# A change to a kernel

A Trainium2 kernel in raw Bass. Each change is traced through the code before it is run; then its result is given, and at the end why.

## The inputs

From the reference program:

~~~python
D_MODEL = 1024
BATCH = 1
SEQ = 256
DEPTH = 2
MIX_WIDTH = D_MODEL
A_HEADS = 8
A_HEAD_DIM = 64
IDX_HEADS = 8
IDX_DIM = 64
TOPK_MAX = 256
Q_BLOCK = 128
B_HEADS = 4
B_KEY_DIM = 64
B_VAL_DIM = 128
GATE_RANK = 16
GATE_TAU = 16.0
CHUNK = 64
D_FF = 2816
N_EXPERTS = 8
TOP_K_EXPERTS = 2
MOE_BLOCK = 256
N_DENSE = (DEPTH + 1) // 2
N_MOE = DEPTH // 2
DN_ALPHA = (2 * DEPTH) ** 0.25
DN_BETA = (8 * DEPTH) ** -0.25
NORM_EPS = 1e-5
A_Q_W = A_HEADS * A_HEAD_DIM
A_K_W = A_HEAD_DIM
A_V_W = A_HEAD_DIM
I_Q_W = IDX_HEADS * IDX_DIM
I_K_W = IDX_DIM
I_W_W = IDX_HEADS
B_Q_W = B_HEADS * B_KEY_DIM
B_K_W = B_HEADS * B_KEY_DIM
B_V_W = B_HEADS * B_VAL_DIM
B_G_W = B_HEADS * B_VAL_DIM
B_A_W = GATE_RANK
SEG_WIDTHS = (A_Q_W, A_K_W, A_V_W, I_Q_W, I_K_W, I_W_W, B_Q_W, B_K_W, B_V_W, B_G_W, B_A_W)
VALUE_SEGS = (2, 8)
PROJ_WIDTH = A_Q_W + A_K_W + A_V_W + I_Q_W + I_K_W + I_W_W + B_Q_W + B_K_W + B_V_W + B_G_W + B_A_W
kernel_name = 'hybrid_dsa_gla_deepnorm_moe'
def setup_inputs(seed: int = 0) -> dict:
    key = jax.random.key(seed)
    ks = jax.random.split(key, 20)
    f32 = jnp.float32
    nrm = lambda k, shape: jax.random.normal(k, shape, f32)
    col_scale = jnp.concatenate([
        jnp.full((w,), DN_BETA if i in VALUE_SEGS else 1.0, f32) for i, w in enumerate(SEG_WIDTHS)])
    return {
        'x': nrm(ks[0], (BATCH, SEQ, D_MODEL)),
        'c': nrm(ks[1], (BATCH, D_MODEL)),
        'w_in': nrm(ks[2], (DEPTH, D_MODEL, PROJ_WIDTH)) * (D_MODEL ** -0.5) * col_scale,
        'w_a2': nrm(ks[3], (DEPTH, GATE_RANK, B_HEADS * B_KEY_DIM)) * (GATE_RANK ** -0.5),
        'b_a': 0.1 * nrm(ks[4], (DEPTH, B_HEADS * B_KEY_DIM)),
        'gla_norm_g': 1.0 + 0.1 * nrm(ks[5], (DEPTH, B_VAL_DIM)),
        'w_out': nrm(ks[6], (DEPTH, MIX_WIDTH, D_MODEL)) * (MIX_WIDTH ** -0.5) * DN_BETA,
        'w_mod': nrm(ks[7], (DEPTH, D_MODEL, 6 * D_MODEL)) * (D_MODEL ** -0.5) * 0.1,
        'b_mod': 0.01 * nrm(ks[8], (DEPTH, 6 * D_MODEL)),
        'ln_g': 1.0 + 0.1 * nrm(ks[9], (DEPTH, 2, D_MODEL)),
        'ln_b': 0.02 * nrm(ks[10], (DEPTH, 2, D_MODEL)),
        'ffn_w_gate': nrm(ks[11], (N_DENSE, D_MODEL, D_FF)) * (D_MODEL ** -0.5),
        'ffn_w_up': nrm(ks[12], (N_DENSE, D_MODEL, D_FF)) * (D_MODEL ** -0.5),
        'ffn_w_down': nrm(ks[13], (N_DENSE, D_FF, D_MODEL)) * (D_FF ** -0.5) * DN_BETA,
        'w_router': nrm(ks[14], (N_MOE, D_MODEL, N_EXPERTS)) * (D_MODEL ** -0.5),
        'b_router': 0.01 * nrm(ks[15], (N_MOE, N_EXPERTS)),
        'moe_w_gate': nrm(ks[16], (N_MOE, N_EXPERTS, D_MODEL, D_FF)) * (D_MODEL ** -0.5),
        'moe_w_up': nrm(ks[17], (N_MOE, N_EXPERTS, D_MODEL, D_FF)) * (D_MODEL ** -0.5),
        'moe_w_down': nrm(ks[18], (N_MOE, N_EXPERTS, D_FF, D_MODEL)) * (D_FF ** -0.5) * DN_BETA,
    }
def setup_inputs(seed=0):
    import zlib
    import numpy as np
    out = dict(_drawn_inputs(seed))
    spreads = {}
    factors = {'b_a': 4.067, 'b_mod': 2.701, 'b_router': 21.744}
    for name, (base, spread) in spreads.items():
        noise = np.random.default_rng([zlib.crc32(name.encode()), seed]).standard_normal(out[name].shape)
        drawn = base * np.exp(spread * noise) if base else spread * noise
        out[name] = __import__('jax').numpy.asarray(drawn.astype(out[name].dtype))
    for name, factor in factors.items():
        out[name] = (out[name] * factor).astype(out[name].dtype)
    return out
~~~

## The kernel

This version passes the check below. Parts that the changes do not touch are left out, as marked.

~~~python
from contextlib import ExitStack
import concourse.bass as bass
from concourse import mybir
F32 = mybir.dt.float32
F32R = mybir.dt.float32r
I32 = mybir.dt.int32
ALU = mybir.AluOpType
ACT = mybir.ActivationFunctionType
AX = mybir.AxisListType
P = 128
D = 1024
KT = D // P
T = 256
TT = T // P
DEPTH = 2
# ... lines 16 to 28 left out
WMAX = 1024
NRAW = 14
# ... lines 31 to 34 left out
PER_EXPERT, FIRST = 35, 8
# ... lines 36 to 53 left out
NIN = len(W_IN_UNITS)
W_OUT_ORDER = (0, 2, 1, 3)
NU = NIN + len(W_OUT_ORDER)
PLAIN = 2
NSPLIT = NU - PLAIN
KW = 200
MODS = [(0, 2), (0, 3), (0, 4), (1, 0), (1, 1), (1, 3), (1, 4), (0, 5), (1, 2), (1, 5)]
FIRST_MOD = 2
# ... lines 62 to 68 stand in the diff
X_AFTER = (9, 11)
HF0, HF1, YC0, YC1, X0 = range(5)
NROWBUF = X0 + 8
# ... lines 72 to 78 stand in the diff
YT_BANK, YT_PAIR = (6, 7, 0, 3), (2, 3, 0, 1)
HEAD_GROUPS = [(0, range(p, 8, 2), 128) for p in range(2)] + [(1, range(g + p, g + p + 4, 2), 256) for g in (0, 4) for p in range(2)]
NG = len(HEAD_GROUPS)
def hybrid_decoder(nc, x, c, w_in, w_a2, b_a, gla_norm_g, w_out, w_mod, b_mod, ln_g, ln_b,
                   ffn_w_gate, ffn_w_up, ffn_w_down, w_router, b_router,
                   moe_w_gate, moe_w_up, moe_w_down, out):
    ctx = ExitStack()
    with ctx:
# ... lines 87 to 130 left out
        modT = place("modT", [P, DEPTH * 48])
# ... lines 132 to 154 left out
        over = top[0]
# ... lines 156 to 164 left out
        d10_H = place("d10_H", [P, 2, D], F32R, at=over - 24 * 1024)
        d10_L = place("d10_L", [P, 2, D], F32R, at=over - 16 * 1024)
        hidT10_H = place("hidT10_H", [P, 2, 2, P], F32R, at=over + 24 * 1024)
        hidT10_L = place("hidT10_L", [P, 2, 2, P], F32R, at=over + 26 * 1024)
# ... lines 169 to 171 left out
        top[0] = over
# ... lines 173 to 219 left out
        spare_at = top[0]
        mod_first = place("mod_first", [P, KT, 2 * D], at=over)
        top[0] = spare_at
        mod_acc = [place(f"mod_acc{i}", [P, D]) for i in range(2)]
        c_wide = [place("c_wide0", [P, 4, 32], at=stage_at + 512), place("c_wide1", [P, 4, 32])]
        assert top[0] <= 229344, top[0]
        mod_row = [[place(f"mod_row{l}_{i}", [P, D], at=at) for i, at in enumerate(
            [hfull_at, hfull_at + 4096, ycat_at, ycat_at + 4096] + [over + (32 if l else 48) * 1024 + 4096 * j for j in range(4 if l else 8)]
            + [over + 56 * 1024, over + 60 * 1024, over + 64 * 1024] * l)]
            for l in range(DEPTH)]
        u_at = [over - 48 * 1024, over - 40 * 1024, over - 8 * 1024, hidT_at]
        uh_at = [over - 32 * 1024, over - 24 * 1024, over - 16 * 1024]
        u_raw = [place(f"u_raw{i}", [P, KT, UNITC], at=at) for i, at in enumerate(u_at)]
        u_low = [place(f"u_low{i}", [P, KT, UNITC], F32R, at=at) for i, at in enumerate(u_at)]
        u_high = [place(f"u_high{i}", [P, KT, UNITC], F32R, at=at) for i, at in enumerate(uh_at)]
        raw_at = [over + 8192 * i for i in (0, 1, 2, 3, 6, 7, 8, 9, -6, -5, -4, -3, -2, -1)]
        assert over + 80 * 1024 <= end
        raw_w = [place(f"raw_w{i}", [P, 2, WMAX], at=raw_at[i]) for i in range(NRAW)]
        one_P = place("one_P", [P, TT, SLOTS], at=over + 40 * 1024)
# ... lines 239 to 242 left out
        x_rows = place("x_rows", [P, GROUPS, 256], at=hTL_at + 4096)
        last_G = place("last_G", [P, TT, GROUPS, P], at=rows_at)
        gate3_half = place("gate3_half", [P, 512], at=hfull_at + 6144)
        back = [[place(f"back{t}_{j}", [P, D], at=over + (32 + 8 * t + 4 * j) * 1024) for j in range(2)] for t in range(TT)]
        last_S = place("last_S", [P, GROUPS, T], at=hTH_at)
# ... lines 248 to 254 stand in the diff
        for name in """const c_ld x_ld stage_ld stage2_ld small_ld rows_ld wa2_ld pads stageT cols_rd cact mod_sum row_ps ik row_rd mod_ps modT x_ln xT_ps hfull hT_H hT_L
            brow_ld gn_ld wH wL proj evac idx_ps relu idxacc dve_chain act_chain pool_chain z_ps az decay
            qe ke kx_e kfac_rd gla_in hfull_a lnm wo at_ps at_sb at_msk o_ps ssq rms lg_ps lg_sb nmax pexp pt_ps pt_sb pv_ps ycat
            yT_ps yT_H yT_L mv rstd x_n g3 stored
            f_guH f_guL f_gu f_silu f_hid f_t f_tH f_tL f_dH f_dL f_d
# ... lines 260 to 267 left out
        m_ld = [sem(f"s_m_ld{i}") for i in range(NRAW)]
# ... lines 269 to 272 left out
        def row_landed(n):
            return 16 + 16 * sum(ROW_BUF[i] == ROW_BUF[n] for i in range(n + 1))
        def rows_done(n):
            return n - sum(i < n for i in PE_ROWS)
        def row_before(n):
            return max((i for i in range(n) if ROW_BUF[i] == ROW_BUF[n]), default=None)
# ... lines 279 to 296 left out
        def unit_landed(l, u):
            return 16 * sum(len(unit_parts(i, v)) for i in range(l + 1) for v in range(NU)
                            if v % 4 == u % 4 and (i < l or v <= u))
        def landed(first, g, ends):
            total = 0
            for i in range(first, g + 1, NRAW):
                n = i - FIRST
# ... lines 304 to 307 left out
        def slot_landed(pr, n, ends):
            g = FIRST + n
            return pr * landed(g, g + PER_PAIR - NRAW, False) + landed(g % NRAW, g, ends)
        @block.sync
        def _(sp):
            for i, (a, k) in enumerate(FIRST_ROWS):
# ... lines 314 to 319 left out
            def load_mod_rows(*rows):
                for n in rows:
                    m, l, a, k = MOD_ROWS[n]
                    mix = int(n >= ROWS_MIX1)
                    before = row_before(n)
                    if before in PE_ROWS:
                        sp.wait_ge(s["row_ps"], 1)
                    elif before is not None:
                        sp.wait_ge(s["row_rd"], rows_done(before + 1))
                    if n == 0:
                        sp.wait_ge(s["mod_ps"], 1)
                    if n in (6, 66):
                        sp.wait_ge(s["proj"], mix * NU + U_KEYS + 1)
                    if n in (12, 72):
                        sp.wait_ge(s["pv_ps"], 2 * mix + 2)
                    if n in (9, 69):
                        sp.wait_ge(s["at_ps"], 3 * mix + 3)
                    if n == 14:
                        sp.wait_ge(s["pv_ps"], 2)
                    if n == 74:
                        sp.wait_ge(s["yT_L"], 8)
                    if n == ROWS_DENSE:
                        sp.wait_ge(s["hT_L"], 4)
                        sp.wait_ge(s["f_gu"], 2)
                        sp.wait_ge(s["x_ln"], 2)
                    if n == ROWS_MIX1:
                        sp.wait_ge(s["x_ln"], 4)
                    sp.dma_start(mod_row[mix][ROW_BUF[n]][:], w_mod[l, k * P:(k + 1) * P, a * D:(a + 1) * D])\
                        .then_inc(row_ld[ROW_BUF[n]], 16)
            def unit_load(l, u):
                if u >= 4:
                    sp.wait_ge(s["proj"], l * NU + u - 3)
                elif l:
                    if u < 2:
                        sp.wait_ge(s["f_guL"], 2 * (STEPS - 2))
                    elif u == 2:
                        sp.wait_ge(s["f_gu"], 2 * (STEPS - 1))
                    else:
                        sp.wait_ge(s["f_d"], 4 * STEPS)
                for src, at in unit_parts(l, u):
                    sp.dma_start(u_raw[u % 4][:, :, at:at + src.shape[-1]], src.rearrange("(k p) f -> p k f", p=P))\
                        .then_inc(w_ld[u % 4], 16)
            rows_after_unit = ({3: (0, 1), 4: (2, 3), 5: (4, 5), 8: (6, 7), 9: (8, 9, 10, 11), 15: (12, 13)},
                               {5: (64, 65), 8: (66, 67), 9: (68, 69, 70, 71), 15: (72, 73)})
            def mixer_loads(l):
                for u in range(NU):
                    unit_load(l, u)
                    load_mod_rows(*rows_after_unit[l].get(u, ()))
            mixer_loads(0)
            def dense_gu(q):
                if q == 0:
                    sp.wait_ge(s["yT_L"], 4)
                elif q == 1:
                    sp.wait_ge(s["proj"], NU)
                elif q == 2:
                    sp.wait_ge(s["row_rd"], 16)
                    sp.wait_ge(s["row_ps"], 1)
# ... lines 377 to 383 left out
            load_mod_rows(*range(14, ROWS_DENSE))
            dense_gu(0)
            dense_gu(1)
            for q in range(STEPS):
                if 1 <= q < STEPS - 1:
                    dense_gu(q + 1)
                if q >= 2:
                    sp.wait_ge(s["f_dL"], 2 * (q - 1))
                sp.dma_start(raw_d[q % 2][:], ffn_w_down[0, q * FC:(q + 1) * FC, :].rearrange("(k p) f -> p k f", p=P))\
                    .then_inc(f_ld["d"][q % 2], 16)
                load_mod_rows(*step_rows(q))
            mixer_loads(1)
            load_mod_rows(*range(74, len(MOD_ROWS)))
            mg, mu, md = moe_w_gate[0], moe_w_up[0], moe_w_down[0]
            sp.wait_ge(s["yT_L"], 8)
# ... lines 399 to 407 stand in the diff
                    sp.dma_start(raw_w[i][:, 1, 0:CHUNK_W[c]], mu[e, :, f].rearrange("(p b) f -> b p f", b=KT)[k]).then_inc(m_ld[i], 16)
            def load_down(e, pr, n, c):
                for a in (1, 0, *range(2, TILES[c] // 2)):
                    i = (FIRST + n + a) % NRAW
# ... lines 412 to 414 left out
                    sp.dma_start(raw_w[i][:].rearrange("p j d -> p (j d)"),
                                 md[e, first:first + 256, :].rearrange("(p j) d -> p (j d)", j=2)).then_inc(m_ld[i], 16)
            def expert_loads(e, pr, par, following):
                n = par * PER_EXPERT
                for cc in (1, 2, 3):
                    if cc < 3:
                        load_gate_up(e, pr, n + GU_AT[cc], cc)
                    elif following is not None:
                        load_gate_up(following, pr, n + GU_AT[cc], 0)
                    load_down(e, pr, n + DOWN_AT[cc - 1] - (KT if cc == 3 and following is None else 0), cc - 1)
# ... lines 425 to 431 stand in the diff
                pair_loads(pair, pair, pair * 2 + 2)
            sp.wait_ge(s["npass"], 1)
            npass = sp.value_load(npass_i[0:1, 0:1], min_val=1, max_val=PASSES)
            n_last = sp.value_load(npass_i[0:1, 1:2], min_val=LAST1, max_val=LAST2)
# ... lines 436 to 446 left out
        def _(pool):
# ... lines 448 to 485 left out
            def norm_power(ph):
                for t in range(TT):
                    pool.wait_ge(s["mv"], ph * TT + t + 1)
                    link(pool.tensor_scalar(veps[:, t:t + 1], mv[:, t, 1:2], EPS, None, ALU.add))
                    rows = pool.tensor_tensor(rstd[:, t:t + 1], veps[:, t:t + 1], half_neg[:, 0:1], ALU.pow)
# ... lines 491 to 528 left out
            gate_bias(1, 5, gate3_row)
# ... lines 530 to 548 left out
        def _(act):
# ... lines 550 to 556 left out
            A(c_act[:], c_col[:], ACT.Silu).then_inc(s["cact"], 1)
            def conv_unit(l, u):
                act.wait_ge(w_ld[u % 4], unit_landed(l, u))
                if u >= PLAIN + 3:
                    act.wait_ge(s["proj"], l * NU + u - 2)
                elif l:
                    act.wait_ge(s["f_gu"], 2 * (STEPS - 1))
                dst, src = u_high[(u - PLAIN) % 3], u_raw[u % 4]
                if u == U_KEYS:
                    A(dst[:, :, 0:P], src[:, :, 0:P], ACT.Copy).then_inc(s["wH"], 1)
                else:
                    A(dst[:], src[:], ACT.Copy).then_inc(s["wH"], 1)
            def evacuate(l, u):
                b = bank[4 + u % 2]
                act.wait_ge(s["proj"], l * NU + u + 1)
                two = b[:].rearrange("p (a t) -> p a t", a=2)
                if u in (U_IQ0, U_IQ1):
                    v = u - U_IQ0
                    last = A(iqT[:, 2 * v:2 * v + 2, :], two, ACT.Copy, scale=SQ)
                elif u in (U_AQ0, U_AQ1):
                    v = u - U_AQ0
                    last = A(aqT[:, 2 * v:2 * v + 2, :], two, ACT.Copy, scale=SQ)
                elif u == U_KEYS:
                    A(ikP[0:64, 0, :], b[64:128, 0:T], ACT.Copy)
                    A(ikP[64:128, 1, :], b[64:128, 0:T], ACT.Copy)
                    own = b[:, T:T + 144].rearrange("p (t h) -> p t h", t=2)
                    A(iw[:], own[:, :, 0:8], ACT.Copy, scale=8 ** -0.5).then_inc(s["ik"], 1)
                    A(akP[0:64, 0, :], b[0:64, 0:T], ACT.Copy)
                    A(akP[64:128, 1, :], b[0:64, 0:T], ACT.Copy)
                    last = A(av[:], own[:, :, 8:72], ACT.Copy)
                elif u == U_BQ:
                    last = A(bqT[:], two, ACT.Copy, scale=SQ)
                elif u == U_BK:
                    last = A(bkT[:], two, ACT.Copy)
                elif u == U_BA:
                    last = A(baT[:], b[:, 0:T], ACT.Copy)
                elif u in (U_BV0, U_BV1):
                    v = u - U_BV0
                    last = A(bv[:, :, v * 256:v * 256 + 256], two, ACT.Copy)
# ... lines 596 to 598 left out
                last.then_inc(s["evac"], 1)
            def high_of_tokens(ph):
                for h in ((1, 0) if ph else (0, 1)):
                    if ph and h:
                        act.wait_ge(s["hfull_a"], ph * KT)
# ... lines 604 to 614 stand in the diff
                    for kt in range(4, KT):
                        A(hfull[:, kt, t * P:(t + 1) * P], b[:, (kt - 4) * P:(kt - 3) * P], ACT.Identity,
                          scale=ln_mod[:, ph, 0, kt:kt + 1], bias=ln_mod[:, ph, 1, kt:kt + 1]).then_inc(s["hfull_a"], 1)
            def decay_in(l):
                act.wait_ge(s["z_ps"], l + 1)
# ... lines 620 to 641 left out
            def prob_copy(l, g):
                act.wait_ge(s["pt_ps"], l * NG + g + 1)
                dst = pT0[:, 4 * g:4 * g + 4, :] if g < 2 else pT1[:, 4 * (g - 2):4 * (g - 2) + 4, :]
                A(dst, bank[PT_BANK[g]][:].rearrange("p (a b) -> p a b", a=4), ACT.Copy).then_inc(s["pt_sb"], 1)
            def mixer(l):
# ... lines 647 to 664 left out
                if l == 0:
                    act.wait_ge(s["stageT"], 2)
                    for j in range(2):
                        A(c_wide[j][:], c_act[:, 4 * j:4 * j + 4].unsqueeze(2).broadcast_to([P, 4, 32]), ACT.Copy, scale=1.0 / 32).then_inc(s["cact"], 1)
# ... lines 669 to 674 left out
                A(at_sb[:, 2, :], bank[2][:], ACT.Copy).then_inc(s["at_sb"], 1)
# ... lines 676 to 697 left out
                act.wait_ge(s["row_rd"], rows_done(68) if l else 8)
# ... lines 699 to 701 left out
                for i, b in enumerate(YT_BANK):
                    act.wait_ge(s["yT_ps"], 4 * l + i + 1)
                    k = 2 * YT_PAIR[i]
                    A(hT_H[:, k:k + 2, :], bank[b][:].rearrange("p (a t) -> p a t", a=2), ACT.Copy).then_inc(s["yT_H"], 1)
                    if i == 1:
# ... lines 707 to 716 stand in the diff
                if q == 1:
                    act.wait_ge(s["proj"], NU)
                else:
                    act.wait_ge(s["f_gu"], 2 * (q - 1))
                for i, k in enumerate("gu"):
                    act.wait_ge(f_ld[k][2 if q == 2 else b], 16 if q == 2 else 16 * (q // 2 + q % 2))
                    A(gu_H[b][:, :, i * FC:(i + 1) * FC], gate_up_in(q)[i], ACT.Copy).then_inc(s["f_guH"], 1)
            normalise(0)
            high_of_tokens(1)
            def dense_conv_d(q, dst):
                act.wait_ge(f_ld["d"][q % 2], 16 * (q // 2 + 1))
                for j in range(2):
                    if 1 <= q < STEPS - 1:
                        act.wait_ge(s["f_d"], 4 * q)
                    A(dst[:, j, :], raw_d[q % 2][:, j, :], ACT.Copy).then_inc(s["f_dH"], 1)
            def hidden_high(t, b, dst):
                A(dst[:, t], bank[b][:, 0:256].rearrange("p (a t) -> p a t", a=2), ACT.Copy).then_inc(s["f_tH"], 1)
# ... lines 734 to 763 left out
            def silu_chunk(pr, par, cc):
                E, w = pr * 2 + par, HALF[cc % 3]
                act.wait_ge(s["m_used"], pr * PER_PAIR + (FIRST + par * PER_EXPERT + GU_AT[cc] + KT if cc else KT) + FREE)
# ... lines 767 to 771 left out
            def expert_rows(E, pr, n):
                act.wait_ge(s["m_used"], pr * PER_PAIR + FIRST + n + FREE)
                act.wait_ge(s["y_kept"], E * 16 + 16)
                for g in range(GROUPS):
                    for h in range(2):
                        last = A(y_sum[32 * g:32 * g + 32, h * 512:h * 512 + 512], bank[3 + g][64 * h:64 * h + 32, :], ACT.Copy)
# ... lines 778 to 785 left out
            act.wait_ge(s["proj"], 2 * NU)
            normalise(2)
            for i, (t, h) in enumerate(XB_ORDER):
                act.wait_ge(s["xb_ps"], i + 1)
                A(xb[t][:, h * 512:(h + 1) * 512], bank[XB[t][h]][:], ACT.Copy).then_inc(s["xsplit"], 1)
# ... lines 791 to 794 left out
            def act_expert(pr, par, ends):
# ... lines 796 to 799 left out
                silu_chunk(pr, par, 1)
                if ends:
                    act.wait_ge(s["y_kept"], E * 16 + 32)
                    A(tick[:, 3:4], tick[:, 0:1], ACT.Copy).then_inc(s["y_all"], 1)
                silu_chunk(pr, par, 2)
                if not ends:
                    silu_chunk(pr, par, 3)
            act.wait_ge(s["npass"], 1)
            n_last = act.value_load(npass_i[0:1, 1:2], min_val=LAST1, max_val=LAST2)
            with act.Fori(0, n_last) as pr:
                act_expert(pr, 0, False)
                act_expert(pr, 1, False)
            act_expert(n_last, 0, False)
            act.wait_ge(s["modT"], 11)
            act_expert(n_last, 1, True)
            for h in range(2):
                p = slice(64 * h, 64 * h + 64)
                A(gate3_half[p, :], gate3_row[p, h * 512:(h + 1) * 512], ACT.Copy).then_inc(s["g3"], 1)
            act.wait_ge(s["m_st"], 1)
            A(last_S[:, 0:2, :], bank[6][:].rearrange("p (g t) -> p g t", g=2), ACT.Copy)
            A(last_S[:, 2, :], bank[7][:, 0:T], ACT.Copy).then_inc(s["m_S"], 1)
        @block.tensor
        def _(pe):
            mm = nc.tensor.matmul
            def mm4(out_ap, lhsT, rhs, start, stop):
                for q in range(4):
                    p = slice(32 * q, 32 * q + 32)
                    last = mm(out_ap[p], lhsT[:, p], rhs, start=start, stop=stop)
# ... lines 828 to 849 left out
            def gate_sum(m, banks):
                for h, b in enumerate(banks):
                    last = mm(bank[b][:], ones[:, 0:P], mod_acc[m % 2][:, h * 512:(h + 1) * 512], start=True, stop=True)
                last.then_inc(s["mod_ps"], 1)
# ... lines 854 to 869 left out
            def project(l, u, between=None):
                b = bank[4 + u % 2]
                if u < PLAIN:
                    pe.wait_ge(w_ld[u % 4], unit_landed(l, u))
                    if l and u == U_BQ:
                        for t in range(TT):
                            tok = slice(t * P, (t + 1) * P)
                            for ct in range(2):
                                for kt in KT_ORDER:
                                    if ct == 0:
                                        token_tile(2 * l, t, kt)
                                    last = mm(b[:, ct * T + t * P:ct * T + (t + 1) * P], u_raw[u % 4][:, kt, ct * P:(ct + 1) * P],
# ... lines 882 to 884 left out
                    elif u == U_BA:
                        for kt in range(KT):
                            q = kt % 4 * BLK
                            last = mm(b[q:q + BLK, 0:T], u_raw[u % 4][:, kt, 0:BLK], hfull[:, kt, :], start=(kt < 4), stop=(kt >= 4))
                    else:
                        for ct in range(2):
                            for kt in range(KT):
                                if ct == 0:
                                    pe.wait_ge(s["hfull"], kt + 1)
                                last = mm(b[:, ct * T:(ct + 1) * T], u_raw[u % 4][:, kt, ct * P:(ct + 1) * P], hfull[:, kt, :],
                                          start=(kt == 0), stop=(kt == KT - 1))
                    last.then_inc(s["proj"], 1)
# ... lines 897 to 910 left out
                else:
# ... lines 912 to 915 left out
                                       hT_H[:, kt, :], hT_L[:, kt, :], kt == 0, kt == KT - 1)
                    if u == U_KEYS:
                        for t in range(TT):
                            for kt in range(KT):
# ... lines 920 to 935 stand in the diff
                u, v = NIN + i, W_OUT_ORDER[i]
                pe.wait_ge(s["wL"], l * NSPLIT + u - PLAIN + 1)
                WH, WL = u_high[(u - PLAIN) % 3], u_low[u % 4]
                for t in tiles:
# ... lines 940 to 943 left out
                if kts[-1] == 3:
                    last.then_inc(s["proj" if t else "wo"], 1)
            def head_products(l, lhsT, rhs, groups, free, signal):
                for k in groups:
# ... lines 948 to 950 left out
                    for i, h in enumerate(heads):
                        for p in range(2):
                            half = slice(64 * p, 64 * p + 64)
                            last = mm(bank[k % 4 + p][:, i * keys:(i + 1) * keys], lhsT[half, h // 2, t * P:(t + 1) * P],
# ... lines 955 to 970 left out
            def mixer(l):
# ... lines 972 to 977 left out
                for pr in range(2):
                    last = mm(bank[6][:, pr * T:(pr + 1) * T], wa2[:, pr * P:(pr + 1) * P], baT[:], start=True, stop=True)
# ... lines 980 to 994 left out
                for pr in range(2):
                    last = mm(bank[2][:, pr * T:(pr + 1) * T], kx[:, pr, :], qxP[:, pr, :, :].rearrange("p a b -> p (a b)"),
# ... lines 997 to 1015 left out
                for h in range(B_HEADS):
                    e = slice(h * B_DV, (h + 1) * B_DV)
                    last = mm(bank[6][:, e], at_sb[:, 0, e], bv[:, 0, e], start=True, stop=True)
                last.then_inc(s["o_ps"], 1)
                for h in range(B_HEADS):
                    e = slice(h * B_DV, (h + 1) * B_DV)
                    mm(bank[7][:, e], at_sb[:, 1, e], bv[:, 1, e], start=True, stop=False)
                    last = mm(bank[7][:, e], at_sb[:, 2, e], bv[:, 0, e], start=False, stop=True)
# ... lines 1024 to 1053 left out
                pe.wait_ge(s["row_rd"], rows_done(72) if l else 8)
                gate_sum(10 if l else 2, (1, 2))
                for t in range(TT):
                    for i in (2, 3):
                        project_out(l, i, range(4, 8), (t,))
                        project_out(l, i, range(0, 4), (t,))
                        if l == 0 and t == 0 and i == 2:
# ... lines 1061 to 1073 stand in the diff
                return last
            def hidden_transposes(t, b):
                for j in range(2):
                    last = nc.tensor.transpose(b[:, j * P:(j + 1) * P], hid[:, t, j * P:(j + 1) * P], ident[:])
                return last
# ... lines 1079 to 1087 left out
            def gate_up_plain(t):
                for i, (k, raw) in enumerate((("g", raw_g), ("u", raw_u))):
                    pe.wait_ge(f_ld[k][1], 16)
                    for kt in KT_ORDER:
                        if i == 0:
                            token_tile(1, t, kt)
                        last = mm(bank[t][:, i * FC:(i + 1) * FC], hfull[:, kt, t * P:(t + 1) * P], raw[1][:, kt, :],
# ... lines 1095 to 1098 left out
            for q in range(STEPS):
# ... lines 1100 to 1123 left out
                if q < STEPS - 1:
                    pe.wait_ge(s["f_hid"], 2 * q + 1)
                    if q in MOD_AT_STEP:
                        m = MOD_AT_STEP[q]
                        pe.wait_ge(s["row_rd"], rows_done((m - 1) * KT))
                        pe.wait_ge(s["f_tL"], 2 * q)
                        sum_chunk(mod_acc[m % 2], bank[4][:, T:T + KT]).then_inc(s["mod_ps"], 1)
# ... lines 1131 to 1135 left out
            for t in range(2):
# ... lines 1137 to 1140 left out
                if t == 0:
# ... lines 1142 to 1144 left out
                    pe.wait_ge(s["row_rd"], rows_done(ROWS_MIX1))
                    gate_sum(9, (0, 1))
                pe.wait_ge(s["f_tL"], 2 * q + 1 + t)
                for j in range(2):
                    pe.wait_ge(s["f_dL"], 2 * q + j + 1)
# ... lines 1150 to 1156 stand in the diff
                for k in range(4):
                    last = nc.tensor.transpose(bank[XB[t][h]][:, k * P:(k + 1) * P], hfull[:, 4 * h + k, t * P:(t + 1) * P], ident[:])
# ... lines 1159 to 1164 stand in the diff
                               start=(kt == KT_ORDER[0]), stop=(kt == KT_ORDER[-1]))
                if t == 0:
                    tokens_back(0)
            last.then_inc(s["rt_ps"], 1)
            for i in range(1, 4):
# ... lines 1170 to 1179 left out
            def gather(g):
                o = bank[(6, 4, 5)[g]][:, 0:256]
                for t in range(TT):
                    for q in range(4):
                        last = mm(o[32 * q:32 * q + 32], one_P[:, t, 32 * g:32 * g + 32], xb[t][:, 256 * q:256 * q + 256],
                                  start=(t == 0), stop=(t == TT - 1))
                last.then_inc(s["xg_ps"], 1)
            def gate_up_tile(pr, n, k, c, i, ends=False):
                W = raw_w[(FIRST + n) % NRAW]
                pe.wait_ge(m_ld[(FIRST + n) % NRAW], slot_landed(pr, n, ends))
                cols = W[:, :, 0:CHUNK_W[c]].rearrange("k m (j r) -> k m j r", r=256)
                for g in range(GROUPS):
                    for q in range(4):
                        last = mm(bank[g][32 * q:32 * q + 32, 0:2 * HALF[c]].rearrange("s (m j r) -> s m j r", m=2, r=64),
                                  xg[:, i, g, k, :], cols[:, :, :, 64 * q:64 * q + 64], start=(k == 0), stop=(k == KT - 1))
                last.then_inc(s["m_used"], 1)
            def down_pairs(E, pr, par, n, c, ends):
# ... lines 1197 to 1199 left out
                for a in range(TILES[c] // 2):
                    W = raw_w[(FIRST + n + a) % NRAW]
                    pe.wait_ge(m_ld[(FIRST + n + a) % NRAW], slot_landed(pr, n + a, ends))
                    for g in range(GROUPS):
                        for q in range(4):
                            h, b = q // 2, q % 2
                            last = mm(bank[3 + g][32 * q:32 * q + 32, :], heT[(par + c) % 2][:, g, 2 * a + b, :], W[:, b, h * 512:(h + 1) * 512],
                                      start=(c == 0 and a == 0), stop=(c == 2 and a == TILES[c] // 2 - 1))
                    last.then_inc(s["m_used"], 1)
            pe.wait_ge(s["G"], 1)
# ... lines 1210 to 1218 stand in the diff
                E = pr * 2 + par
                for cc in (1, 2, 3):
                    if cc < 3 or not ends:
                        if cc == 3:
                            pe.wait_ge(s["xg"], E + 2)
# ... lines 1224 to 1240 left out
            for t in range(TT):
                for g in range(GROUPS):
                    if t == 0:
                        pe.wait_ge(s["m_y1"], n_done + g + 1)
                    for h in range(2):
                        half = slice(64 * h, 64 * h + 64)
                        last = mm(bank[(6, 0)[t] + h][:], last_S[half, g, t * P:(t + 1) * P], y_last[half, g, :],
# ... lines 1248 to 1251 left out
        def _(dve):
# ... lines 1253 to 1258 left out
            def conditioning(l, a, o):
                c0 = 48 * l + 8 * a
                return V.scalar_tensor_tensor(out=modT[:, c0:c0 + 8], in0=o, scalar=0.0 if a % 3 == 0 else 1.0,
                                              in1=cols[:, c0:c0 + 8], op0=ALU.add, op1=ALU.add)
            dve.wait_ge(s["cact"], 1)
            before = [0, 0]
            for i, (a, k) in enumerate(FIRST_ROWS):
# ... lines 1266 to 1286 left out
            last.then_inc(s["modT"], 1)
            dve.wait_ge(s["modT"], 1)
            def gate_apply(m, banks, row):
                dve.wait_ge(s["mod_ps"], m)
                dve.wait_ge(s["brow_ld"], 16 * (GATES[m] + 1))
                for h, b in enumerate(banks):
                    cc = slice(h * 512, (h + 1) * 512)
                    last = V.scalar_tensor_tensor(out=row[:, cc], in0=bank[b][:], scalar=1.0, in1=row[:, cc],
                                                  op0=ALU.add, op1=ALU.add)
                last.then_inc(s["modT"], 1)
            def modulate_first():
                for kt in range(KT):
                    dve.wait_ge(s["xT_ps"], kt // 2 + 1)
                    V.tensor_scalar(hfull[:, kt, :], bank[kt // 2][:, (kt % 2) * T:(kt % 2 + 1) * T],
                                    modT[:, 8 + kt:9 + kt], modT[:, kt:kt + 1], ALU.mult, ALU.add).then_inc(s["hfull"], 1)
# ... lines 1302 to 1307 left out
            def norm_and_modulation(ph):
                base = 48 * ((ph + 1) // 2) + 24 * ((ph + 1) % 2)
                sc = modT[:, base + 8:base + 16]
                V.tensor_tensor(ln_mod[:, ph, 0, :], ln_cols[:, 8 * ph:8 * ph + 8], sc, ALU.mult)
                link(V.tensor_tensor(ln_mod[:, ph, 1, :], ln_cols[:, 32 + 8 * ph:40 + 8 * ph], sc, ALU.mult))
                V.tensor_tensor(ln_mod[:, ph, 1, :], ln_mod[:, ph, 1, :], modT[:, base:base + 8], ALU.add).then_inc(s["lnm"], 1)
                dve.wait_ge(s["lnm"], ph + 1)
            def low_of_tokens(ph):
                for i, h in enumerate((1, 0) if ph else (0, 1)):
# ... lines 1317 to 1320 left out
            def condition_rows(rows):
                for n in rows:
                    m, l, a, k = MOD_ROWS[n]
                    row, acc = mod_row[int(n >= ROWS_MIX1)][ROW_BUF[n]], mod_acc[m % 2][:]
                    dve.wait_ge(row_ld[ROW_BUF[n]], row_landed(n))
                    if n:
                        dve.wait_ge(s["row_rd"], rows_done(n))
                    if k == 0:
                        if m >= 4:
                            dve.wait_ge(s["mod_ps"], m - 2)
                        last = V.tensor_scalar(acc, row[:], c_act[:, 0:1], None, ALU.mult)
                    else:
                        last = V.scalar_tensor_tensor(out=acc, in0=row[:], scalar=c_act[:, k:k + 1], in1=acc,
                                                      op0=ALU.mult, op1=ALU.add)
                    last.then_inc(s["row_rd"], 1)
# ... lines 1336 to 1342 left out
            def layer_norm(ph, terms):
                dve.wait_ge(s["modT"], (2, 9, 10)[ph])
# ... lines 1345 to 1347 left out
                for t in range(TT):
# ... lines 1349 to 1354 left out
                    link(last)
                    V.bn_aggr(mv[:, t, :], stats[:, t]).then_inc(s["mv"], 1)
                    if ph == 0 and t == 0:
                        dve.wait_ge(s["mod_ps"], 4)
# ... lines 1359 to 1366 stand in the diff
                    low_of_tokens(ph + 1)
            def norm_out(ph):
                for t in range(TT):
                    dve.wait_ge(s["x_n"], TT * ph + t + 1)
                    link(V.tensor_tensor(x_sb[:, t, :], ycat[:, t, :], lng_row[:], ALU.mult))
                    V.tensor_tensor(x_sb[:, t, :], x_sb[:, t, :], lnb_row[:], ALU.add).then_inc(s["x_ln"], 1)
            def indexer(l):
                for k, (t, heads, keys) in enumerate(HEAD_GROUPS):
                    dve.wait_ge(s["relu"], l * NG + k + 1)
                    for i, h in enumerate(heads):
# ... lines 1377 to 1436 left out
            def logits(l, groups):
                for k in groups:
                    t, heads, keys = HEAD_GROUPS[k]
                    dve.wait_ge(s["lg_ps"], l * NG + k + 1)
                    for i, h in enumerate(heads):
# ... lines 1442 to 1467 left out
            def mixer(l):
# ... lines 1469 to 1479 left out
                else:
                    condition_rows(range(0, 2))
                low_unit(l, U_IQ1)
                if l == 0:
                    condition_rows(range(2, 4))
# ... lines 1485 to 1490 left out
                condition_rows(range(64, 66) if l else range(4, 6))
# ... lines 1492 to 1500 left out
                condition_rows(range(66, 69) if l else range(6, 9))
# ... lines 1502 to 1511 left out
                for i, b in enumerate(YT_BANK):
                    dve.wait_ge(s["yT_H"], 4 * l + i + 1)
                    k = slice(2 * YT_PAIR[i], 2 * YT_PAIR[i] + 2)
                    V.tensor_tensor(hT_L[:, k, :], bank[b][:].rearrange("p (a t) -> p a t", a=2),
                                    hT_H[:, k, :].bitcast(F32), ALU.subtract).then_inc(s["yT_L"], 1)
                    if i == 1:
# ... lines 1518 to 1529 stand in the diff
                def terms(t, h):
                    dve.wait_ge(s["proj" if t else "wo"], l * NU + NIN + 3 + h if t else 2 * l + 1 + h)
                    return bank[4 + 2 * t + h]
                layer_norm(ph, terms)
# ... lines 1534 to 1548 left out
            for q in range(STEPS):
# ... lines 1550 to 1568 left out
                condition_rows(step_rows(q))
                dve.wait_ge(s["f_tH"], 2 * q + 1)
                if q in MOD_AT_STEP:
                    conditioning(*MODS[MOD_AT_STEP[q] - FIRST_MOD], bank[4][:, T:T + KT]).then_inc(s["modT"], 1)
# ... lines 1573 to 1578 left out
            gate_apply(9, (0, 1), g_row)
# ... lines 1580 to 1656 left out
            link(V.tensor_tensor(turn[:, 0, :], at[:, 1, :], at[:, 0, :], ALU.subtract))
            link(V.tensor_scalar(turn[:, 1, :], turn[:, 0, :], -1.0, None, ALU.mult))
            link(V.tensor_tensor(turn, turn, other, ALU.mult))
            link(V.tensor_tensor(turn, turn, at, ALU.add))
            V.tensor_copy(row_back[:], turn).then_inc(s["row_back"], 1)
# ... lines 1662 to 1667 stand in the diff
                    dve.wait_ge(s["m_hid"], E * 9 + 3 * cc + (g + 1))
                    V.transpose(heT[(par + cc) % 2][:, g, 0:w // 32, :].rearrange("s n c -> s (n c)"), he[:, g, 0:w]).then_inc(s["m_tH"], 1)
                for g in range(GROUPS):
                    dve.wait_ge(s["m_silu"], E * 9 + 3 * cc + g + 1)
                    h = he[:, g, 0:w].rearrange("s (j b c) -> s j b c", b=2, c=32)
# ... lines 1673 to 1690 left out
            def accumulate(E, quarters, banks):
                for i, b in zip(quarters, banks):
# ... lines 1693 to 1722 left out
            for t in range(TT):
# ... lines 1724 to 1726 left out
                link(V.tensor_tensor(ycat[:, t, :], ycat[:, t, :], gate3_row[:], ALU.mult))
# ... lines 1728 to 1730 left out
            dve.wait_ge(s["m_used"], n_last * PER_PAIR + FIRST + PER_PAIR - KT + FREE)
# ... lines 1732 to 1750 left out
_INS = ["x", "c", "w_in", "w_a2", "b_a", "gla_norm_g", "w_out", "w_mod", "b_mod", "ln_g", "ln_b",
        "ffn_w_gate", "ffn_w_up", "ffn_w_down", "w_router", "b_router", "moe_w_gate", "moe_w_up", "moe_w_down"]
_OUTS = [((1, T, D), "float32")]
def kernel(**inputs):
# ... lines 1755 to 1763 left out
    for i, (shape, dtype) in enumerate(_OUTS):
# ... lines 1765 to 1768 left out
~~~

## The check

Each version is built for the chip and then run in the instruction-level simulator with its race detector on. The run must end, and the outputs must be finite and agree with the reference within bounds. A version can fail by a data race, a semaphore race, a deadlock, NaN or inf, wrong values, a read of memory that it has not written, or a refusal by the build. The simulator fills memory that was never written with NaN and refuses most reads of bytes that still belong to an earlier tile.

## Change 1, to the kernel above

~~~diff
--- before.py
+++ after.py
@@ -62,7 +62,7 @@
 GATES = {2: 0, 9: 1, 10: 2, 11: 3}
 MOD_ROWS = [(m + FIRST_MOD, l, a, k) for m, (l, a) in enumerate(MODS) for k in range(KT)]
 ROWS_DENSE, ROWS_MIX1 = 24, 64
-PE_ROWS = range(16, 24)
+PE_ROWS = (*range(16, 24), *range(72, 80))
 ROWS_AT_STEP = (0, 5, 5, 5, 5, 4, 4, 4, 4, 4, 0)
 MOD_AT_STEP = {3: 5, 5: 6, 6: 7, 8: 8}
 FIRST_ROWS = [(1, k) for k in range(4)] + [(a, k + 4 * a) for k in range(4) for a in (1, 0)] + [(0, k) for k in range(4, 8)]
@@ -72,7 +72,7 @@
 HF, YC = [HF0, HF1], [YC0, YC1]
 ROW_BUF = (YC + YC + YC + HF + [YC0, X0 + 4, X0 + 2, X0 + 3] + HF + [X0 + i for i in range(8)] + HF
            + (HF + YC) * 10
-           + YC + HF + [YC0, X0 + 6, X0 + 4, X0 + 5] + HF + [X0 + i for i in range(4)] + HF)
+           + YC + HF + [YC0, X0 + 6, X0 + 4, X0 + 5] + HF + [X0 + i for i in range(6)])
 PT_BANK = (6, 7, 0, 1, 3, 0)
 TOKEN_BANK = {1: ((1, 2), (4, 5)), 2: ((0, 1), (2, 3)), 3: ((1, 2), (0, 3))}
 KT_ORDER = (4, 5, 6, 7, 0, 1, 2, 3)
@@ -248,7 +248,7 @@
         y_last = place("y_last", [P, GROUPS, 512], at=hfull_at)
         score, dsel, prob, relu = [score0, score1], [dsel0, dsel1], [prob0, prob1], [relu_a, relu_b]
         xb = [place(f"xb{t}", [P, D], at=over + (32 + 4 * t) * 1024) for t in range(TT)]
-        XB, XB_ORDER = ((4, 5), (6, 3)), ((0, 0), (1, 0), (1, 1), (0, 1))
+        XB, XB_ORDER = ((6, 5), (4, 3)), ((0, 0), (1, 0), (1, 1), (0, 1))
         gate3_row = mod_acc[0]
         bank = [ctx.enter_context(nc.psum_tensor(f"bank{i}", [P, 512], F32)) for i in range(8)]
         s = {}
@@ -399,9 +399,9 @@
             def slot_free(pr, n):
                 if not isinstance(pr, int) or pr or n >= NRAW - FIRST:
                     sp.wait_ge(s["m_used"], pr * PER_PAIR + FIRST + n - NRAW + 1 + FREE)
-            def load_gate_up(e, pr, n, c):
+            def load_gate_up(e, pr, n, c, tiles=range(KT)):
                 f = slice(CHUNK_AT[c], CHUNK_AT[c] + CHUNK_W[c])
-                for k in range(KT):
+                for k in tiles:
                     i = (FIRST + n + k) % NRAW
                     slot_free(pr, n + k)
                     sp.dma_start(raw_w[i][:, 0, 0:CHUNK_W[c]], mg[e, :, f].rearrange("(p b) f -> b p f", b=KT)[k]).then_inc(m_ld[i], 16)
@@ -425,7 +425,7 @@
             def pair_loads(pair, pr, following):
                 expert_loads(pair * 2, pr, 0, pair * 2 + 1)
                 expert_loads(pair * 2 + 1, pr, 1, following)
-            load_gate_up(0, 0, -FIRST, 0)
+            load_gate_up(0, 0, -FIRST, 0, (0, 1, 2, 3, 4, 6, 7))
             sp.wait_ge(s["proj"], 2 * NU)
             last = NE // 2 - 1
             with sp.Fori(0, last) as pair:
@@ -604,11 +604,20 @@
                     else:
                         act.wait_ge(s["hfull"], ph * KT + (KT if ph else 4 * h + 4))
                     A(hT_H[:, 4 * h:4 * h + 4, :], hfull[:, 4 * h:4 * h + 4, :], ACT.Copy).then_inc(s["hT_H"], 1)
+            def row_copies(l, banks):
+                act.wait_ge(s["row_ps"], l + 1)
+                for h, b in enumerate(banks):
+                    last = A(mod_acc[l][:, h * 512:h * 512 + 512], bank[b][:], ACT.Copy)
+                last.then_inc(s["cact"], 1)
             def normalise(ph):
                 for t in range(TT):
                     act.wait_ge(s["rstd"], TT * ph + t + 1)
                     A(ycat[:, t, :], ycat[:, t, :], ACT.Identity, scale=rstd[:, t:t + 1], bias=shift_n[:, t:t + 1])\
                         .then_inc(s["x_n"], 1)
+                    if ph == 2 and t:
+                        row_copies(1, (4, 5))
+                        for j, w in enumerate((moe_w_gate, moe_w_up)):
+                            act.dma_start(raw_w[5][:, j, :], w[0, 0, :, 0:WMAX].rearrange("(p b) f -> b p f", b=KT)[5]).then_inc(m_ld[5], 16)
                     act.wait_ge(s["lnm"], ph + 1)
                     act.wait_ge(s["xT_ps"], 4 * (ph + 1) + 2 * t + 1)
                     b = bank[TOKEN_BANK[ph + 1][t][1]]
@@ -707,10 +716,7 @@
                         conv_unit(l, NIN + 2)
                 conv_unit(l, NIN + 3)
                 if l == 0:
-                    act.wait_ge(s["row_ps"], 1)
-                    for h in range(2):
-                        last = A(mod_acc[0][:, h * 512:h * 512 + 512], bank[1 + h][:], ACT.Copy)
-                    last.then_inc(s["cact"], 1)
+                    row_copies(0, (1, 2))
             mixer(0)
             def dense_conv_gu(q):
                 b = (q + 1) % 2
@@ -920,16 +926,16 @@
                                 last = mm4(b[:, T + t * 72:T + (t + 1) * 72], hfull[:, kt, t * P:(t + 1) * P], W[:, kt, P:KW],
                                            start=(kt == 0), stop=(kt == KT - 1))
                 last.then_inc(s["proj"], 1)
-            def row_products(banks):
+            def row_products(l, banks):
                 pe.wait_ge(s["cact"], 3)
                 pe.wait_ge(s["modT"], 2)
                 for j in range(2):
                     for h, b in enumerate(banks):
                         for q in range(4):
-                            n = PE_ROWS[4 * j + q]
+                            n = PE_ROWS[8 * l + 4 * j + q]
                             if h == 0:
                                 pe.wait_ge(row_ld[ROW_BUF[n]], row_landed(n))
-                            last = mm(bank[b][32 * q:32 * q + 32, :], c_wide[j][:, q, :], mod_row[0][ROW_BUF[n]][:, h * 512:h * 512 + 512],
+                            last = mm(bank[b][32 * q:32 * q + 32, :], c_wide[j][:, q, :], mod_row[l][ROW_BUF[n]][:, h * 512:h * 512 + 512],
                                       start=(j == 0), stop=(j == 1))
                 last.then_inc(s["row_ps"], 1)
             def project_out(l, i, kts, tiles=range(TT)):
@@ -1061,13 +1067,10 @@
                             pe.wait_ge(s["row_rd"], 16)
                             sum_chunk(mod_acc[1], bank[0][:, 0:KT]).then_inc(s["mod_ps"], 1)
                         elif l == 0 and t == 0:
-                            row_products((1, 2))
+                            row_products(0, (1, 2))
                         elif l == 0 and i == 2:
                             pe.wait_ge(s["cact"], 4)
                             sum_chunk(mod_acc[0], bank[3][:, 0:KT]).then_inc(s["mod_ps"], 1)
-                        elif l and t and i == 2:
-                            pe.wait_ge(s["row_rd"], rows_done(len(MOD_ROWS)))
-                            gate_sum(11, (0, 3))
             def gate_up(b, sH, sL, buf):
                 for kt in range(KT):
                     last = mm3(b[:], sH(kt), sL(kt), gu_H[buf][:, kt, :], gu_L[buf][:, kt, :], kt == 0, kt == KT - 1)
@@ -1150,7 +1153,7 @@
                     down(t, j, ybank[t], False, j == 1).then_inc(s["f_d"], 1)
             mixer(1)
             transposed_tile(3, 0)
-            pe.wait_ge(s["modT"], 11)
+            row_products(1, (4, 5))
             transposed_tile(3, 1)
             def tokens_back(i):
                 t, h = XB_ORDER[i]
@@ -1159,6 +1162,8 @@
                 last.then_inc(s["xb_ps"], 1)
             pe.wait_ge(s["small_ld"], 32)
             for t in range(TT):
+                if t:
+                    pe.wait_ge(s["cact"], 5)
                 for kt in KT_ORDER:
                     token_tile(3, t, kt)
                     last = mm4(bank[(7, 5)[t]][:, 0:NE], hfull[:, kt, t * P:(t + 1) * P], wr[:, kt, :],
@@ -1210,9 +1215,11 @@
             pe.wait_ge(s["xsplit"], 4)
             for g in range(GROUPS):
                 gather(g)
+            gate_sum(11, (3, 7))
             pe.wait_ge(s["xg"], 1)
             for k in range(KT):
                 gate_up_tile(0, k - FIRST, k, 0, 0)
+            pe.wait_ge(s["modT"], 11)
             pe.wait_ge(s["npass"], 1)
             n_last = pe.value_load(npass_i[0:1, 1:2], min_val=LAST1, max_val=LAST2)
             def pe_expert(pr, par, final, ends):
@@ -1359,8 +1366,6 @@
                         conditioning(0, 4, bank[3][:, 0:KT]).then_inc(s["modT"], 1)
                         dve.wait_ge(s["modT"], 4)
                         norm_and_modulation(0)
-                if ph == 2:
-                    gate_apply(11, (0, 3), gate3_row)
                 for t in range(TT):
                     modulate(ph + 1, t)
                 if ph < 2:
@@ -1518,12 +1523,13 @@
                         low_unit(l, NIN + 1)
                 condition_rows(range(69, 72) if l else range(9, 12))
                 low_unit(l, NIN + 2)
-                condition_rows(range(72, 76) if l else range(12, 14))
                 if l:
                     gate_apply(10, (1, 2), g_row)
+                else:
+                    condition_rows(range(12, 14))
                 low_unit(l, NIN + 3)
-                condition_rows(range(76, 80) if l else range(14, 16))
                 if l == 0:
+                    condition_rows(range(14, 16))
                     gate_apply(2, (1, 2), g_row)
                     dve.wait_ge(s["mod_ps"], 3)
                     conditioning(0, 3, bank[0][:, 0:KT]).then_inc(s["modT"], 1)
@@ -1662,6 +1668,7 @@
             link(V.tensor_scalar(spare, other, -1.0, 1.0, ALU.mult, ALU.add))
             V.tensor_tensor(gate_back[:], v2[:, 0:2, :], spare, ALU.mult)
             norm_out(2)
+            gate_apply(11, (3, 7), gate3_row)
             def hidden_chunk(pr, par, cc):
                 E, w = pr * 2 + par, HALF[cc % 3]
                 def blocks(g):
~~~

### Trace

1. The hunks in order.
- `PE_ROWS` gains rows 72 to 79.
- `ROW_BUF`: rows 78 and 79 move from HF to X0+4 and X0+5.
- `XB` becomes banks ((6,5),(4,3)).
- `load_gate_up` gains `tiles`; the first call skips tile 5 (raw_w[5], m_ld[5]).
- `row_copies(l, banks)` is new. `normalise(2)` calls it at t=1 with banks 4 and 5, writing mod_acc[1], raising `cact`, then issuing two ACT DMAs into raw_w[5]. Mixer 0 uses the same helper.
- `row_products` takes l and reads `mod_row[l]`. The old `gate_sum(11, (0, 3))` in mixer 1 goes.
- After mixer 1, `row_products(1, (4, 5))` replaces the wait on `modT` 11 between the two transposed tiles.
- The router's t=1 waits for `cact` 5.
- `gate_sum(11, (3, 7))` follows the gathers, and the `modT` 11 wait follows the first gate/up tiles.
- DVE drops `gate_apply(11)` from `layer_norm(2)`, drops `condition_rows` 72 to 79, and adds `gate_apply(11, (3, 7), gate3_row)` after `norm_out(2)`.

2. Row indices. The first line of `ROW_BUF` gives 24 rows and `(HF + YC) * 10` gives 40, so the tail starts at row 64. Rows 64, 65 are YC; 66, 67 HF; 68 YC0; 69 X0+6; 70 X0+4; 71 X0+5; 72, 73 HF; 74 to 79 X0 to X0+5. That totals 80, matching 10 mods times 8. `mod_row[1]` has 4+4+3 = 11 entries, and X0+6 is index 10, so every index is in range.

3. Row loads. Row 78 has `row_before` 70, so sp waits for `row_rd` at `rows_done(71)` = 71-8 = 63. Row 79 has 71, so it waits for 64. DVE's rows end at 71, whose increment makes `row_rd` 64; both waits can be met. Row 76 uses X0+2, last used by row 16, a PE row, so it waits for `row_ps` 1, raised in mixer 0. `rows_done(72)` is still 64. No load hangs here.

4. Is raw_w[5] free? `raw_at[5]` is over+56K, spanning to over+64K, exactly X0+4 and X0+5. The sp call skips tile 5. ACT issues that tile after `act.wait_ge(s["row_ps"], l + 1)`, which is 2, and PE has then read rows 78 and 79. Both halves add 16 to m_ld[5], the same 32 that sp's two DMAs added. That closes. The width is WMAX, while `CHUNK_W[0]` is on a left-out line, so its equality is not shown.

5. The X rows at over+32K to over+48K meet `xb` at over+32K and over+36K. ACT writes `xb` after `normalise(2)`, which contains the wait for `row_ps` 2. This closes too.

6. The HF rows. `hfull` occupies KT*T*4 = 8192 bytes from hfull_at. Row 72 is HF0 at hfull_at, under `hfull` kt 0 to 3; row 73 is HF1 at hfull_at+4096, under kt 4 to 7. Formerly DVE consumed them through `condition_rows(range(72, 76))` in the mixer, before the final layer norm. Now their reader is `mm(bank[b]..., mod_row[l][ROW_BUF[n]][:, h * 512:...])` in `row_products(1, (4, 5))`, placed after `transposed_tile(3, 0)`. Who rewrites `hfull` after mixer 1, and does that writer wait for PE?

7. ACT in `normalise(2)`, t=0: it waits for `rstd` 5, scales `ycat`, and raises `x_n`. The condition `if ph == 2 and t` is false, so no `row_copies` runs. It waits for `lnm` 3, then `xT_ps` at 4*3+0+1 = 13, and writes `hfull[:, kt, 0:128]` for kt 4 to 7. `xT_ps` 13 belongs to the tile (3,0) transposes, which PE issues before `row_products(1)`. The first `row_ps` 2 wait is at t=1, after those writes.

8. Exact overlap: `hfull[:, 4, 0:128]` starts at hfull_at+4096, which is columns 0 to 127 of row 73. kt 5, 6 and 7 cover columns 256 to 383, 512 to 639 and 768 to 895. In `row_products(1)`, j=0 gives n = `PE_ROWS[8]` = 72, then 73, 74, 75; each is read with columns 0 to 511 for h=0 and, after four rows of four, columns 512 to 1023 for h=1. PE reads row 73 in both passes while ACT may already be writing it.

9. Could another wait order them? `lnm` comes from DVE's `norm_and_modulation`, which shows no wait on `row_ps`. The printed lines wait for `row_ps` 2 only in the new `row_copies(1, ...)`. The old code raised `row_ps` only once, so an unchanged left-out wait cannot be for 2. The old `modT` 11 wait on PE protected nothing here, and it has moved. In-order PE issue puts the transposes before the row products, which is the wrong direction for this hazard. The Trainium skill's overview states that engines run in parallel and synchronise only through semaphores. The write-after-read is open.

10. DVE has the matching hazard. `modulate(ph + 1, t)` follows in `layer_norm(2)`. Its body is left out, but ACT's share is kt 4 to 7 and the router reads all eight, so kt 0 to 3 over row 72 are presumably DVE's. The finding does not need it.

11. Does mixer 0 share the fault? Rows 22 and 23 are HF there, read by `row_products(0, (1, 2))` inside the output projection at t=0, i=3. The ACT hfull writes of phase 0 wait for `xT_ps` 5, from transposes issued after the mixer, hence after the row products on PE. Mixer 0 is therefore ordered, and the moved call is what breaks mixer 1.

12. Banks 4 and 5 for `row_products(1)`: `terms` for t=0 reads 4 and 5, and t=0's normalisation follows it before the transposes of tile 0. `row_copies` reads them before `cact` 5. The router's t=1 in bank 5 waits for `cact` 5. tokens_back(0) takes bank 6, XB[1][0] takes bank 4 after that wait, and XB[0][1] reuses bank 5 last; the waits for it are in left-out lines.

13. `cact` counts 1, then 3 after the two c_wide copies, 4 after `row_copies(0)` and 5 after `row_copies(1)`; the waits for 4 and 5 match. `mod_ps` reaches 11 at `gate_sum(11, (3, 7))`, which `gate_apply(11)` waits for, and the gate sum uses mod_acc[1] while gate3_row is mod_acc[0]. PE waits for `modT` 11 only after that sum. No cycle shows in the printed lines.

14. Weighing. The buffer arithmetic, the raw_w[5] hand-over and the counts hold. ACT's phase-2, tile-0 write of `hfull` kt 4 to 7 against PE's read of row 73 has no ordering on any schedule, since ACT's only gate from PE there is an `xT_ps` value that precedes the read on PE. The expected outcome is a reported data race on SBUF at hfull_at+4096; corrupted gate values would be its consequence, met later.

Verdict before the run: it fails with a data race (chance of passing: 5 in 100).

### Result

The version read memory that it had not written, or went out of bounds.

~~~text
RuntimeError: Attempt to read data for sbuf tensor mod_row1_0_179 (id: 136) accessed memory that's potentially conflicting with
  - hfull_52 (line 96, 
~~~

## Trying a fix

Step 10 names the half reported: `mod_row1_0` is HF0, row 72, under kt 0 to 3 of `hfull`; steps 7 to 9 give the missing order. The message is cut after `hfull_52 (line 96, `. The row products must precede the tile 0 transposes, after banks 4 and 5 are free.

~~~diff
--- before.py
+++ after.py
@@ -1153,6 +1153,7 @@
                     down(t, j, ybank[t], False, j == 1).then_inc(s["f_d"], 1)
             mixer(1)
+            pe.wait_ge(s["x_n"], 5)
+            row_products(1, (4, 5))
             transposed_tile(3, 0)
-            row_products(1, (4, 5))
             transposed_tile(3, 1)
             def tokens_back(i):
~~~

The printed ACT writes of tile 0 wait for `xT_ps` 13, now raised after PE has read rows 72 to 79; DVE's writes likely wait for the same tile. `x_n` 5 follows `mv` 5, hence DVE's reads of banks 4 and 5. No count changes, and the row loads need nothing from the transposes. The risk is a second fault so far hidden, such as `c_wide0`, which lies in the staging area and must now last through mixer 1. Chance of passing: 71 in 100.

The patched version failed with a data race.

~~~text
PsumBankConflict: PSUM bank conflict (core 0): Activation READ(bank3) and the earlier DVE READ(bank3) both use PSUM bank 3, partitions 0-31, and nothing orders them: the earlier instruction is DVE instruction #595 and engine Activation is only synchronized with DVE instructions through #581. Two engines may not access one 2048-byte PSUM bank within the same 32-partition quadrant at the same time, reads included and whether or not their bytes overlap (here partitions 0-127 on DVE and 0-31 on Activation): the bank is one single-ported RAM per partition and the hardware does not arbitrate. On trn2 the NEFF runs to completion and NRT reports TRAINIUM_NC_ERROR_TYPE_PSUM_COLLISION (NRT_EXEC_COMPLETED_WITH_ERR, code 1004), a colliding read can return corrupted data and a colliding Activation or DVE write is mostly dropped; measured for every pairing of a PE write, an Activation read or write and a DVE read or write in one block, clean across quadrants and across banks. Order the two with a semaphore wait, or put them on different banks. (neuron-cc's scheduler fences such pairs, in a pass co
~~~

### A second try, on top of the first

The first try removed the reported `hfull` fault; the new one it hid. DVE's read of bank 3 over 128 partitions is likely `gate_apply(11, (3, 7), gate3_row)`; Activation's over partitions 0-31 fits g=0, h=0 of `bank[3 + g][64 * h:64 * h + 32, :]` in `expert_rows`. The text is cut after `in a pass co`. The moved `gate_apply` signals `modT` 11, which PE awaits only after eight gate/up tiles have raised `m_used`. If the loop's first pass calls `expert_rows` before any down product, likely in left-out lines, its `m_used` and `y_kept` waits carry no `modT` 11. Activation is known only through DVE #581, not #595. A direct wait for `modT` 11 before the loop supplies the order, whichever `m_used` count applies; the later printed wait comes too late.

~~~diff
--- before.py
+++ after.py
@@ -812,4 +812,5 @@
                     silu_chunk(pr, par, 3)
             act.wait_ge(s["npass"], 1)
+            act.wait_ge(s["modT"], 11)
             n_last = act.value_load(npass_i[0:1, 1:2], min_val=LAST1, max_val=LAST2)
             with act.Fori(0, n_last) as pr:
~~~

All Activation reads of bank 3 in the expert loop now follow both reads in `gate_apply`. That call needs `mod_ps` 11, which PE raises after the gathers and before the expert loop, and `norm_out(2)` needs `x_n` from an earlier Activation stage, so no cycle shows. No count moves. The risks are a bank 3 read in the left-out lines before the new wait, and another conflict on bank 7 or in `c_wide0` still hidden. Chance of passing: 77 in 100.

The patched version passed the check.

The passing run confirms that both reports are gone. The second patch was not tested apart from the first, and neither was run on a chip. The patches cure by order. Tile 0's transposes no longer run ahead of the row products, and Activation starts its expert loop only after `modT` 11. The call of `expert_rows` on the first pass is a guess at left-out lines. That DVE's `modulate` writes the reported half of `hfull`, and waits for the same transposes, also rests on left-out lines. If the guess about `expert_rows` is right, PE's `modT` wait before the first gate/up tiles would likely serve too.

## Why change 1 failed

First fault: the check's text says that most reads of bytes which still belong to an earlier tile are refused. Before the change DVE consumed rows 72 and 73 in the mixer, ahead of its own `layer_norm(2)`. The `mv` counts of that layer norm gate Activation through Pool and `rstd`, so both writers of `hfull` came later.

Second fault: the Trainium skill's PSUM page forbids two engines to access one bank × quadrant at once, reads included. Before the change `gate_apply(11, (0, 3), gate3_row)` read its banks inside `layer_norm(2)`, and PE waited for `modT` 11 before `transposed_tile(3, 1)`. Everything that Activation later did on a signal from PE's later work inherited that order.

A chip would be harmed (not run): the Trainium skill's overview calls unsynchronised access by parallel engines a real hazard, and PE could multiply values of `hfull` in place of rows of `w_mod`.

The trace in hindsight. Step 14 went wrong in the kind of failure: "The expected outcome is a reported data race on SBUF at hfull_at+4096". It assumed that the race detector speaks first. Step 6 had already set two names on the same bytes, and step 7 had ACT's writes released by transposes that PE issues before the row products. Write-first was therefore an open order, and in it the refusal can come before any race report.

Step 10 set aside the half that was reported: "The finding does not need it." Row 72 is the first row PE reads, and it is read again in the h=1 pass after four products and the waits for rows 73 to 75.

The cause in steps 6 to 9 stands.

The second fault was not named. Step 12 followed banks 4 and 5, but not banks 3 and 7, to which the gate sum had moved. Step 13 noted "PE waits for `modT` 11 only after that sum" and looked only for a cycle. It did not ask what the `m_used` counts raised between the sum and that wait would release on Activation before DVE had read bank 3.

To carry over. When a change moves the reader of a buffer that shares an address with another named tensor to a later point or another engine, check that every next writer of that address is ordered after the new reader, directly or through other waits. If the write can land first, forecast the stale-tile refusal as well as the race. When a wait moves later, check which counts are now raised before it: other engines may have taken their order from it, and two engines' reads of one PSUM bank × quadrant need that order too.
